# A change to a kernel

A Trainium2 kernel in Tile. Each change is traced through the code before it is run; then its result is given, and at the end why.

## The inputs

From the reference program:

~~~python
D_MODEL = 1024
BATCH = 1
SEQ = 256
DEPTH = 2
HEAD_DIM = 64
A_HEADS = 8
A_KV = 2
B_HEADS = 8
B_KV = 2
C_HEADS = 16
D_FF = 2816
GRID_W = 64
Q_BLOCK = 128
WINDOW = 128
NA_KH = 8
NA_KW = 16
ROPE_THETA = 10000.0
EPS = 1e-6
EVEN_IN = (A_HEADS + 2 * A_KV + B_HEADS + 2 * B_KV) * HEAD_DIM
EVEN_OUT = (A_HEADS + B_HEADS) * HEAD_DIM
ODD_IN = 3 * C_HEADS * HEAD_DIM
ODD_OUT = C_HEADS * HEAD_DIM
NEG_INF = -1e30
kernel_name = "hybrid_axial_window_neighbourhood_encoder"
_drawn_inputs = setup_inputs
def setup_inputs(seed: int = 0) -> dict:
    key = jax.random.key(seed)
    ks = iter(jax.random.split(key, 32))
    f32 = jnp.float32
    n_even = (DEPTH + 1) // 2
    n_odd = DEPTH // 2
    def w(shape, fan_in):
        return jax.random.normal(next(ks), shape, f32) * (fan_in ** -0.5)
    def gain(shape):
        return 1.0 + 0.1 * jax.random.normal(next(ks), shape, f32)
    return {
        "x": jax.random.normal(next(ks), (BATCH, SEQ, D_MODEL), f32),
        "ffn1_norm": gain((DEPTH, D_MODEL)),
        "ffn1_w_gate": w((DEPTH, D_MODEL, D_FF), D_MODEL),
        "ffn1_w_up": w((DEPTH, D_MODEL, D_FF), D_MODEL),
        "ffn1_w_down": w((DEPTH, D_FF, D_MODEL), D_FF),
        "mix_norm": gain((DEPTH, D_MODEL)),
        "ffn2_norm": gain((DEPTH, D_MODEL)),
        "ffn2_w_gate": w((DEPTH, D_MODEL, D_FF), D_MODEL),
        "ffn2_w_up": w((DEPTH, D_MODEL, D_FF), D_MODEL),
        "ffn2_w_down": w((DEPTH, D_FF, D_MODEL), D_FF),
        "even_w_in": w((n_even, D_MODEL, EVEN_IN), D_MODEL),
        "a_q_norm": gain((n_even, HEAD_DIM)),
        "a_k_norm": gain((n_even, HEAD_DIM)),
        "b_sink": 0.5 * jax.random.normal(next(ks), (n_even, B_HEADS), f32),
        "even_w_out": w((n_even, EVEN_OUT, D_MODEL), EVEN_OUT),
        "odd_w_qkv": w((n_odd, D_MODEL, ODD_IN), D_MODEL),
        "c_rel_bias": 0.1 * jax.random.normal(next(ks), (n_odd, C_HEADS, 2 * NA_KH - 1, 2 * NA_KW - 1), f32),
        "odd_w_out": w((n_odd, ODD_OUT, D_MODEL), ODD_OUT),
        "final_norm": gain((D_MODEL,)),
    }
def setup_inputs(seed=0):
    import zlib
    import numpy as np
    out = dict(_drawn_inputs(seed))
    spreads = {}
    factors = {'a_q_norm': 7.02, 'a_k_norm': 7.752, 'b_sink': 42.889, 'c_rel_bias': 3.317}
    for name, (base, spread) in spreads.items():
        noise = np.random.default_rng([zlib.crc32(name.encode()), seed]).standard_normal(out[name].shape)
        drawn = base * np.exp(spread * noise) if base else spread * noise
        out[name] = __import__('jax').numpy.asarray(drawn.astype(out[name].dtype))
    for name, factor in factors.items():
        out[name] = (out[name] * factor).astype(out[name].dtype)
    return out
~~~

## The kernel

This version passes the check below. Parts that the changes do not touch are left out, as marked.

~~~python
from contextlib import ExitStack
from functools import partial
import numpy as np
import concourse.bass as bass
import concourse.tile as tile
from concourse import mybir
F32 = mybir.dt.float32
F32R = mybir.dt.float32r
BF16 = mybir.dt.bfloat16
U16 = mybir.dt.uint16
AF = mybir.ActivationFunctionType
ALU = mybir.AluOpType
AX = mybir.AxisListType
PSUM = bass.MemoryType.PSUM
P = 128
T = 256
NT = 2
D = 1024
KD = D // P
FF = 2816
HD = 64
GRID_W = 64
ROWS = T // GRID_W
EPS = 1e-6
THETA = 10000.0
NEG = -1e30
SCALE = HD ** -0.5
FF_CHUNKS = [512, 512, 512, 512, 512]
FF_MIXED = 256
DOWN = {
# ... lines 31 to 35 left out
FIT = {"wp": 7, "sum": 3}
RAWS = 3
RATE = {0: 0.6, 2: 0.68, 3: 0.51, 5: 0.68}
DOWN_RATE = {0: 1.24, 2: 1.38, 3: 1.32, 5: 1.2}
ENDS = {0: [0.43, 0], 2: [0.4, 1], 3: [0.34, 3], 5: [0.26, 2]}
EVEN_RATE = [0.38, 0.48, 0.48, 0.48, 0.5]
ODD_RATE = [0.51, 0.41, 0.51, 0.49, 0.51, 0.39, 0.49, 0.51]
HELD = 2
X_WAIT = 5
R_WAIT = 3
GLU_WAIT = 6
TURN_WAIT = [1, 16]
SUMS_WAIT = [6, 2]
SILU_WAIT = [3, 4, 2]
NAT_WAIT = 2
ROPE_WAIT = [3, 3]
KB_WAIT = {
# ... lines 53 to 55 left out
KA_WAITS = [[1, 6], [0, 5]]
QA_WAIT = [9, 9]
ROWS, ROWS_WAIT = 4, 30
BIAS_WAIT, BIAS_GAP = 4, [0, 3]
EVEN_GAP = {
# ... lines 61 to 63 left out
ODD_GAP = [[7, 4, 4, 4, 4, 4, 4, 4], [3, 3, 5, 3, 3, 3, 5, 4]]
EVEN_WAITS = {
# ... lines 66 to 68 left out
ODD_WAITS = [
# ... lines 70 to 72 left out
SEVEN = {
# ... lines 74 to 78 left out
AHEAD_RATE = {
# ... lines 80 to 84 left out
SEVEN_RATE = {
# ... lines 86 to 90 left out
SEVEN_WAIT = {
# ... lines 92 to 96 left out
SEVEN_GAP = {
# ... lines 98 to 102 left out
WARM = 6
FILL = [1, 2]
SQ_WAIT = [4, 8]
AHEAD_START = 8
FIRST = [1, 1, 2, 2, 2]
FILLER = 112
HALF = [slice(0, HD), slice(HD, P)]
ROW = 224
BANKS = {"pj": 2, "s": 3, "o": 1, "tp": 2}
ORDERED = {
    mybir.EngineType.PE, mybir.EngineType.Activation, mybir.EngineType.DVE, mybir.EngineType.SP, mybir.EngineType.Pool
}
class Split:
    def __init__(self, raw, uses, last=False, narrow=False, kind="wp", then=None):
        self.raw, self.last, self.narrow, self.kind, self.then = raw, last, narrow, kind, then
        n = raw.shape[1]
        self.left = sum(uses[i % len(uses)] for i in range(n))
        self.parts, self.made = None, 0
    def step(self):
        return 1 if self.narrow else self.raw.shape[1]
class Piece:
    def __init__(self, split, i):
        self.split, self.i, self.w = split, i, split.raw.shape[-1]
def constants():
    f = np.float32
    def angles(pos, dim):
        inv = f(THETA) ** (-np.arange(0, dim, 2, dtype=f) / f(dim))
        a = pos.astype(f)[:, None] * inv[None, :]
        return np.cos(a), np.sin(a)
# ... lines 132 to 158 left out
def pairs(stage):
    return [({"p": "plain", "s": "strassen"}[o[0]], int(o[1:])) for o in DOWN[stage].split()]
class Stage:
    def __init__(self, n):
        self.n, self.hT, self.r = n, [[], []], [None, None]
class Trunk:
    def __init__(self, ctx, tc, a, out):
        self.ctx, self.tc, self.nc, self.a, self.out = ctx, tc, tc.nc, a, out
        pool = lambda name, bufs, **kw: ctx.enter_context(tc.tile_pool(name=name, bufs=bufs, **kw))
# ... lines 168 to 174 left out
        self.rate = RATE[0]
        self.tasks, self.last, self.last_v = [], [], [[], []]
        self.units, self.whole, self.queue, self.due, self.half = self.plan(), [], [], 0, None
        self.live = {kind: 0 for kind in FIT}
        self.ahead = len(FIRST) - RAWS
        self.hts = {}
    def name(self, s):
        self.n += 1
        return f"{s}_{self.n}"
    def bank(self, tag):
        return self.acc.tile([P, 512], F32, tag=tag, name=self.name(tag), bufs=BANKS[tag])
    def t(self, shape, tag, bufs=1, dtype=F32):
        return self.ph.tile(shape, dtype, tag=tag, name=self.name(tag), bufs=bufs)
    def little(self, shape, tag, bufs=1):
        return self.two.tile(shape, F32, tag=tag, name=self.name(tag), bufs=bufs)
    def phase(self, body, *args):
        with self.tc.tile_pool(name=self.name("phase"), bufs=1, reuse_waits="tile") as self.ph:
            body(*args)
    def spawn(self, gen, wait=0):
        task = [wait, gen]
        self.tasks.append(task)
        return task
    def start(self, gen):
        task = self.spawn(gen)
        self.step(task)
        return task
    def step(self, task):
        try:
            task[0] = next(task[1])
        except StopIteration:
            self.tasks.remove(task)
            task[1] = None
    def finish(self, task):
        while task[1] is not None:
            self.tick(False)
    def tick(self, supply=True):
        self.low()
        for task in list(self.tasks):
            task[0] -= 1
            if task[0] <= 0 and task[1] is not None:
                self.step(task)
        if supply:
            self.due += self.rate
            n = self.whole[0].step() if self.whole else 1
            if self.due >= n and self.room():
                self.due = min(self.due - n, n)
                self.supply()
    def room(self):
        if not self.whole:
            return False
        split = self.whole[0]
        return split.made > 0 or self.live[split.kind] < FIT[split.kind]
    def plan(self):
        a = self.a
        def columns(w2d, spans, units=None, kind="narrow"):
            w = sum(n for _, n in spans)
            k = 0
            for nk in units or (4, 4):
                pieces, o = [], 0
                for c0, n in spans:
                    src = w2d[k * P : (k + nk) * P, c0 : c0 + n].rearrange("(k p) n -> p k n", p=P)
                    pieces.append(((slice(0, P), slice(0, nk), slice(o, o + n)), src))
                    o += n
                yield pieces, nk, w, [2], kind
                k += nk
        def ffn(n, l, stage):
            c0 = 0
            for ci, w in enumerate(FF_CHUNKS):
                first = stage == 0 and c0 == 0
                if ci in SEVEN[stage]:
                    for k in range(0, KD, 2):
                        pieces = []
                        for i, name in enumerate(("_w_gate", "_w_up")):
                            src = a[n + name][l][k * P : (k + 2) * P, c0 : c0 + w].rearrange("(k p) n -> p k n", p=P)
                            pieces.append(((slice(0, P), slice(0, 2), slice(i * w, i * w + w)), src))
                        yield pieces, 2, D, [2], "strassen" if k >= KD - 2 * SEVEN[stage][ci] else "wide"
                    c0 += w
                    continue
# ... lines 253 to 255 left out
            for k in range(0, KD, 4):
                pieces = []
                for i, name in enumerate(("_w_gate", "_w_up")):
                    src = a[n + name][l][k * P : (k + 4) * P, c0 : c0 + FF_MIXED].rearrange("(k p) n -> p k n", p=P)
                    pieces.append(((slice(0, P), slice(0, 4), slice(i * FF_MIXED, (i + 1) * FF_MIXED)), src))
                yield pieces, 4, 2 * FF_MIXED, [2], "wide"
            for i, (kind, pair) in enumerate(pairs(stage)):
                src = a[n + "_w_down"][l][2 * pair * P : 2 * (pair + 1) * P, :].rearrange("(k p) n -> p k n", p=P)
                uses = [2, 3 if stage == 5 and i >= len(pairs(stage)) - HELD else 2]
                yield [(slice(0, P), src)], 2, D, uses, "wide" if kind == "plain" else kind
        def even():
            w_in, w_out = a["even_w_in"][0], a["even_w_out"][0]
            for spans in ([(512, 256), (1280, 256)], [(768, 512)], [(0, 512)]):
                yield from columns(w_in, spans)
            for g in (1, 0):
                for nh in range(2):
                    pieces = []
                    for s in range(2):
                        r0 = g * 512 + s * 256
                        src = w_out[r0 : r0 + 256, nh * 512 : nh * 512 + 512].rearrange("(j p) n -> p j n", p=HD)
                        pieces.append((slice(64 * s, 64 * s + 64), src))
                    yield pieces, 4, 512, [2], "narrow"
        def odd():
            w_qkv, w_out = a["odd_w_qkv"][0], a["odd_w_out"][0]
            for g in range(2):
                for i in (1, 0, 2):
                    yield from columns(w_qkv, [(i * D + g * 512, 512)])
            for g in range(2):
                for nh in range(2):
                    src = w_out[g * 512 : g * 512 + 512, nh * 512 : nh * 512 + 512].rearrange("(j p) n -> p j n", p=P)
                    yield [(slice(0, P), src)], 4, 512, [2], "narrow"
# ... lines 287 to 292 left out
    def load(self):
        unit = next(self.units, None)
        if unit is None:
            return
        pieces, nk, w, uses, kind = unit
        if nk * w > 512:
            raw = self.raw.tile([P, nk, w], F32, tag="raw", name=self.name("raw"))
        else:
            raw = self.t([P, nk, w], "raw", 2)
        for sl, src in pieces:
            self.nc.sync.dma_start(raw[sl], src)
        halves = lambda t: t.rearrange("p (a w) -> p a w", a=2)
# ... lines 305 to 309 left out
    def coming(self, splits):
        self.whole += splits
        self.queue += [Piece(split, i) for split in splits for i in range(split.raw.shape[1])]
# ... lines 313 to 317 left out
        def all_sums():
            two = splits[2].raw = self.t([P, 2, 512], "two")
            add(two, second[:, 1:2, :].to_broadcast([P, 2, 512]), halves(flat[:, 512:1536]))
            add(b12, two[:, 1, :], b22)
            add(b11, b12, b21)
# ... lines 323 to 329 left out
    def supply(self):
        self.low()
        if not self.whole:
            return
        split = self.whole[0]
        _, a, w = split.raw.shape
        if split.parts is None:
            if split.kind == "wp":
                split.parts = [self.wp.tile([P, 2, 512], F32R, tag=n, name=self.name(n)) for n in ("hi", "lo")]
# ... lines 339 to 348 left out
    def low(self):
# ... lines 350 to 354 left out
        self.low_part(lo[:, sl], split.raw[:, sl], hi[:, sl])
        if split.then is not None:
            split.then()
            split.then = None
        if split.last and sl.stop == split.raw.shape[1]:
            if self.ahead:
                self.ahead -= 1
            else:
                self.load()
    def take(self, n):
        while len(self.queue) < n:
            self.load()
        got, self.queue = self.queue[:n], self.queue[n:]
        return got
    def mm(self, ps, lh, piece, first, last, sl=slice(None), on=False):
        split = piece.split
        while split.made <= piece.i:
            self.supply()
        if self.half is not None and self.half[0] is split and self.half[1].stop > piece.i:
            self.low()
        (h, l), (wh, wl) = lh, (t[:, piece.i, sl] for t in split.parts)
        mm = partial(self.nc.tensor.matmul, skip_group_check=on)
        mm(ps, h, wh, start=first, stop=False)
        mm(ps, h, wl, start=False, stop=False)
        mm(ps, l, wh, start=False, stop=last)
        split.left -= 1
        self.live[split.kind] -= split.left == 0
        self.tick()
    def high_part(self, hi, src):
        self.nc.scalar.activation(hi, src, AF.Copy)
    def low_part(self, lo, src, hi):
        self.nc.vector.tensor_tensor(lo, src, hi.bitcast(F32), op=ALU.subtract)
    def rstd(self, ss, n, width):
        nc = self.nc
        v = self.two.tile([P, 16], F32, tag="var", name=self.name("var"))
        nc.vector.tensor_scalar(v[:, :n], ss, 1.0 / width, EPS, op0=ALU.mult, op1=ALU.add)
        r = self.two.tile([P, 16], F32, tag=f"rstd{n}", name=self.name("rstd"), bufs=4)
        nc.gpsimd.tensor_tensor(r[:, :n], v[:, :n], self.mhalf[:, :n], op=ALU.pow)
        return r
    def row_rstd(self, tt, dest):
        nc = self.nc
        ss = self.two.tile([P, 2], F32, tag="ss", name=self.name("ss"))
        for i in range(2):
            sq = self.one.tile([P, 512], F32, tag="sq", name=self.name("sq"))
            nc.scalar.activation(sq, self.x[tt][:, i * 512 : i * 512 + 512], AF.Square, accum_out=ss[:, i : i + 1])
            yield 1
        s = self.two.tile([P, 1], F32, tag="s1", name=self.name("s1"))
        nc.vector.tensor_tensor(s, ss[:, 0:1], ss[:, 1:2], op=ALU.add)
        dest[tt] = self.rstd(s, 1, D)[:, 0:1]
    def part_h(self, tb, tt, i, k, j):
        if (i, tt) not in self.hts:
            self.hts[i, tt] = [self.one.tile([P, KD, P], F32R, tag=f"hT{tt}{p}", name=self.name(f"t{p}")) for p in "hl"]
        hi, lo = (t[:, k, :] for t in self.hts[i, tt])
        gain = self.gains[:, i * KD + k : i * KD + k + 1]
        self.nc.scalar.activation(hi, tb[:, j * P : j * P + P], AF.Copy, scale=gain)
        return hi, lo
    def part_l(self, tb, tt, i, k, j, hl):
        gain = self.gains[:, i * KD + k : i * KD + k + 1]
        self.nc.vector.scalar_tensor_tensor(
            hl[1], tb[:, j * P : j * P + P], gain, hl[0].bitcast(F32), op0=ALU.mult, op1=ALU.subtract
        )
    def prepare(self, tt, i, half, dest):
        nc = self.nc
        tb = self.bank("tp")
        for j in range(4):
            b = half * 4 + j
            nc.tensor.transpose(tb[:, j * P : (j + 1) * P], self.x[tt][:, b * P : (b + 1) * P], self.ident)
        yield 1
        his = [self.part_h(tb, tt, i, half * 4 + j, j) for j in range(4)]
        yield 1
        for j, hl in enumerate(his):
            self.part_l(tb, tt, i, half * 4 + j, j, hl)
        dest += his
    def ready(self, tt):
        while len(self.now.hT[tt]) < KD:
            self.tick(False)
        return self.now.hT[tt]
    def rstd_of(self, tt):
        while self.now.r[tt] is None:
            self.tick(False)
        return self.now.r[tt]
    def turned(self, src, n=4):
        tb = self.bank("tp")
        for i in range(n):
            self.nc.tensor.transpose(tb[:, i * P : (i + 1) * P], src[:, i * P : (i + 1) * P], self.ident)
        return tb
    def turned_over(self, m, w):
        two = self.t([P, 512], "turned", 3)
        planes, back = (t.bitcast(U16)[:, : 2 * w] for t in (two, m))
        self.nc.scalar.copy(planes.rearrange("p (h c) -> p h c", h=2), back.rearrange("p (c h) -> p h c", h=2))
        yield TURN_WAIT[0]
        self.nc.sync.dma_start_transpose(back.rearrange("p (j t) -> p j t", t=P), planes)
        yield TURN_WAIT[1]
        self.nc.scalar.copy(planes.rearrange("p (c h) -> p h c", h=2), back.rearrange("p (h c) -> p h c", h=2))
        yield 1
        return two
    def split_psum(self, tb, n, tag, dest):
        hi = self.t([P, n, P], f"{tag}h", 1, F32R)
        lo = self.t([P, n, P], f"{tag}l", 1, F32R)
        flat = lambda t: t.rearrange("p a b -> p (a b)")
        self.high_part(flat(hi), tb[:, : n * P])
        yield 1
        self.low_part(flat(lo), tb[:, : n * P], flat(hi))
        dest += [(hi[:, i, :], lo[:, i, :]) for i in range(n)]
    def stack_q(self, tb, tag, bufs, dest):
        X = [self.t([P, 4 * P], f"{tag}{s}", bufs, F32R) for s in range(2)]
        for s in range(2):
            self.high_part(X[s][HALF[s]], tb[HALF[s]])
        yield 1
        for s in range(2):
            self.low_part(X[s][HALF[1 - s]], tb[HALF[s]], X[s][HALF[s]])
        dest += [[X[s][:, b * P : b * P + P] for s in range(2)] for b in range(4)]
    def stack_k(self, tb, Z, X):
        for s in range(2):
            self.high_part(Z[s][HALF[s]], tb[HALF[s]])
        yield 1
        for s in range(2):
            self.nc.gpsimd.tensor_copy(X[s][HALF[1 - s]], Z[s][HALF[s]].bitcast(F32))
            self.low_part(X[s][HALF[s]], tb[HALF[s]], Z[s][HALF[s]])
    def keys_tiles(self, shape, name, bufs=1):
        Z, X = ([self.t(shape, f"{name}{kind}{s}", bufs, F32R) for s in range(2)] for kind in "zx")
        for s in range(2):
            self.nc.gpsimd.memset(Z[s][HALF[1 - s]].bitcast(F32), 0.0)
        return Z, X
    def project(self, hT, pieces, tag):
        ps = self.bank(tag)
        n = len(pieces)
        for k in range(n):
            self.mm(ps[:, : pieces[k].w], hT[k], pieces[k], k == 0, k == n - 1)
        return ps
    def add_to_x(self, tt, sl, ps, scale, last=True):
        nxt = self.next
        if nxt.n < 6:
            yield 1
        x = self.x[tt][:, sl.start : sl.start + ps.shape[-1]]
        self.nc.vector.scalar_tensor_tensor(x, ps, scale, x, op0=ALU.mult, op1=ALU.add)
        if last:
            self.after(tt, sl, nxt)
    def first_gates(self, W):
        nc, now = self.nc, self.now
        ps = [self.bank("s") for _ in range(NT)]
        turned = []
        def turn(j):
            banks = [self.bank("pj" if j % 2 else "tp") for _ in range(NT)]
            for tt in range(NT):
                if j + tt == 1 and j == 0:
                    self.warm(FILL[0])
                for i in range(2):
                    k = 2 * j + i
                    nc.tensor.transpose(banks[tt][:, i * P : i * P + P], self.x[tt][:, k * P : k * P + P], self.ident)
            return banks
        def parts(j, banks):
            for tt in range(NT):
                now.hT[tt] += [self.part_h(banks[tt], tt, 0, 2 * j + i, i) for i in range(2)]
            for i in range(2):
                self.supply()
                for tt in range(NT):
                    self.part_l(banks[tt], tt, 0, 2 * j + i, i, now.hT[tt][2 * j + i])
                self.low()
        parts(0, turn(0))
        self.warm(FILL[1])
        self.due = -AHEAD_START * RATE[0]
        for tt in range(NT):
            self.spawn(self.row_rstd(tt, now.r), SQ_WAIT[tt])
        for j in range(KD // 2):
            if j + 1 < KD // 2:
                banks = turn(j + 1)
                parts(j + 1, banks)
            for k in (2 * j, 2 * j + 1):
                for tt in range(NT):
                    self.mm(ps[tt], now.hT[tt][k], W[k], k == 0, k == KD - 1)
        return ps
    def ffn(self):
        nc = self.nc
        self.rate = RATE[self.now.n]
        gT = [{}, {}]
        down = pairs(self.now.n)
        tasks = []
        paired = {2 * pair: [] for kind, pair in down if kind == "strassen"}
        sums = {}
        def silu(tt, w, g, s):
            yield 1
            nc.scalar.activation(s[:, :w], g[:, :w], AF.Silu, scale=self.rstd_of(tt))
        def glu(tt, f0, w, u, s):
            yield 1
            m = self.t([P, 512], "glu", 3)
            nc.vector.scalar_tensor_tensor(m[:, :w], u[:, :w], self.now.r[tt], s[:, :w], op0=ALU.mult, op1=ALU.mult)
            self.spawn(transposed(tt, f0, w, m), GLU_WAIT)
        def transposed(tt, f0, w, m):
            n = w // P
            tb = yield from self.turned_over(m, w)
            pairs = [f for f in range(f0, f0 + n) if f in paired and f + 1 < f0 + n]
            parts = []
            for f in pairs:
                yield from quarters(tt, f, tb, f - f0)
            if tt == 1 and f0 + n - 2 in pairs:
                n -= 1
            yield from self.split_psum(tb, n, f"g{tt}_{f0}_", parts)
            for j, part in enumerate(parts):
                gT[tt][f0 + j] = part
            for f in pairs if tt == 1 else []:
                yield from sums_of(f)
        def quarters(tt, f, tb, at):
            block = lambda i: tb[:, (at + i) * P : (at + i + 1) * P]
            if tt == 0:
                paired[f] = self.t([P, 4, P], "quarters")
                nc.scalar.activation(paired[f][:, 0:2, :].rearrange("p a b -> p (a b)"), tb[:, at * P : (at + 2) * P], AF.Copy)
                return
            q = paired[f]
            nc.scalar.activation(q[:, 2, :], block(0), AF.Copy)
            yield 1
            nc.vector.tensor_tensor(
                q[:, 3:1:-1, :], block(1).unsqueeze(1).to_broadcast([P, 2, P]), q[:, 1:3, :], op=ALU.subtract
            )
        def sums_of(f):
            k = paired[f]
            nc.vector.tensor_tensor(k[:, 1, :], k[:, 2, :], k[:, 1, :], op=ALU.subtract)
            nc.vector.tensor_tensor(k[:, 0, :], k[:, 1, :], k[:, 0, :], op=ALU.add)
            yield SUMS_WAIT[0]
            hi, lo = (self.t([P, 4, P], f"k{f}{p}", 1, F32R) for p in "hl")
            self.high_part(hi, k)
            yield SUMS_WAIT[1]
            self.low_part(lo, k, hi)
            sums[f] = [(hi[:, i, :], lo[:, i, :]) for i in (3, 2, 1, 0)]
        K = []
        sevens = SEVEN[self.now.n]
        most = max(sevens.values())
        def x_sums():
            yield SEVEN_WAIT[self.now.n]
            gap = SEVEN_GAP[self.now.n]
            X = []
            for tt in range(NT):
                while len(self.now.hT[tt]) < KD:
                    yield 1
                x = self.t([P, 2, 512], ("shi", "slo")[tt], FIT["sum"], F32R).bitcast(F32)
                X.append(x.rearrange("p a (k t) -> p (a k) t", t=P)[:, : 2 * most, :])
                hi, lo = (t.bitcast(F32)[:, KD - 2 * most :, :] for t in self.hts[self.now.n, tt])
                nc.vector.tensor_tensor(X[tt], hi, lo, op=ALU.add)
# ... lines 593 to 596 left out
            ]:
                nc.vector.tensor_tensor(o, x, y, op=op)
                yield gap
            places = [(f"g0_{sum(FF_CHUNKS[:ci]) // P}_", FF_CHUNKS[ci] // P) for ci in range(max(sevens), len(FF_CHUNKS))]
            places += [(f"k{f}", 4) for f in sorted(paired, reverse=True)]
            for (tag, n), k in zip(places, (k0, k1, k2, k3)):
# ... lines 603 to 605 left out
                self.low_part(lo, k, hi)
                K.append([(hi[:, q, :], lo[:, q, :]) for q in range(most)])
        def seven_gates(f0, w, pairs7):
            while len(K) < 4:
                self.tick(False)
            self.rate = SEVEN_RATE[self.now.n]
            h, M, c = self.now.hT, {}, {}
            op = nc.vector.tensor_tensor
            def copy():
                yield 1
                c["m"] = self.t([P, 512], "glu", 3)
                nc.scalar.activation(c["m"], M["1"], AF.Copy)
            def common():
                yield 1
                while "m" not in c:
                    yield 1
                w = self.t([P, 512], "silu", 2)
                op(w, M["6"], c["m"], op=ALU.add)
                yield 1
                y = self.t([P, 512], "glu", 3)
                op(y, M["5"], w, op=ALU.subtract)
                yield 1
                nc.vector.scalar_tensor_tensor(w, M["7"], -1.0, w, op0=ALU.mult, op1=ALU.add)
                c["y"], c["w"] = y, w
            def first_gate():
                yield 1
                while "m" not in c:
                    yield 1
                s = self.t([P, 512], "silu", 2)
                op(s, M["00"], c["m"], op=ALU.add)
                yield SILU_WAIT[0]
                nc.scalar.activation(s, s, AF.Silu, scale=self.now.r[0])
                c["s"] = s
            def up(tt, o, u, s):
                nc.vector.scalar_tensor_tensor(o, u, self.now.r[tt], s, op0=ALU.mult, op1=ALU.mult)
                self.spawn(transposed(tt, f0, w, o), GLU_WAIT)
                yield 1
            def rest():
                yield 1
                while "s" not in c or "w" not in c:
                    yield 1
                y, z, m = c["y"], c["w"], c["m"]
                op(y, M["01"], y, op=ALU.add)
                yield 1
                tasks.append(self.start(up(0, y, y, c["s"])))
                yield 1
                op(m, M["10"], z, op=ALU.add)
                yield 1
                op(z, M["5"], z, op=ALU.subtract)
                yield 1
                if "11" in M:
                    op(z, M["11"], z, op=ALU.add)
                yield SILU_WAIT[1]
                nc.scalar.activation(m, m, AF.Silu, scale=self.now.r[1])
                yield SILU_WAIT[2]
                tasks.append(self.start(up(1, m, z, m)))
            def product(name, lh, piece, first, last):
                self.mm(M[name], lh, piece, first, last)
            n7 = KD // 2 - pairs7
            M.update((name, self.bank(tag)) for name, tag in [("00", "s"), ("01", "s"), ("10", "s")])
            if n7:
                M["11"] = self.bank("o")
            for q in range(KD // 2):
                k, first, last = 2 * q, q == n7, q == KD // 2 - 1
                if q < n7:
                    pieces = self.take(4)
                    for i in range(2):
                        for n, piece in enumerate(pieces[2 * i : 2 * i + 2]):
                            for tt in range(NT):
                                product(f"{tt}{n}", h[tt][k + i], piece, k + i == 0, tt == n == 1 and i == 1 and q + 1 == n7)
                    continue
                b11, b21, b22, t7, t5, t8, t6 = self.take(7)
                if first:
                    for task in tasks:
                        self.finish(task)
                    M.update((name, self.bank(tag)) for name, tag in [("1", "pj"), ("5", "pj"), ("7", "tp")])
                    M["6"] = self.bank("tp" if n7 else "o")
                j = q - (KD // 2 - most)
                product("1", h[0][k + 1], b11, first, last)
                if last:
                    self.start(copy())
                product("00", h[0][k], b21, q == 0, last)
                if last:
                    tasks.append(self.start(first_gate()))
                product("01", K[0][j], b22, q == 0, last)
                product("7", K[3][j], t7, first, last)
                product("5", K[2][j], t5, first, last)
                product("10", h[1][k], t8, q == 0, last)
                product("6", K[1][j], t6, first, last)
            self.start(common())
            tasks.append(self.start(rest()))
        f0 = 0
        self.spawn(x_sums())
        for ci, w in enumerate(FF_CHUNKS):
            if ci in sevens:
                seven_gates(f0, w, sevens[ci])
                f0 += w // P
                continue
            self.rate = (AHEAD_RATE if ci + 1 in sevens else RATE)[self.now.n]
            tags = ["pj", "s", "s", "pj"] if ci - 1 in sevens else ["s", "s", "pj", "pj"]
            G = self.take(KD)
            S = []
            if self.now.n + ci == 0:
                both = self.first_gates(G)
            for tt in range(NT):
                g = both[tt] if self.now.n + ci == 0 else self.project(self.ready(tt), G, tags[tt])
                S.append(self.t([P, 512], "silu", 2))
                self.start(silu(tt, w, g, S[tt]))
            U = self.take(KD)
            for tt in range(NT):
                u = self.project(self.now.hT[tt], U, tags[NT + tt])
                tasks.append(self.start(glu(tt, f0, w, u, S[tt])))
            f0 += w // P
        w, V = FF_MIXED, self.take(KD)
        for tt in range(NT):
            both = self.project(self.now.hT[tt], V, "s")
            s = self.t([P, 512], "silu", 2)
            self.start(silu(tt, w, both, s))
            tasks.append(self.start(glu(tt, f0, w, both[:, w:], s)))
        W = {}
        parts = [[slice(0, 512), slice(512, 1024)] for _ in range(NT)]
        if self.next.n == 6:
            self.last_gain = self.t([P, D], "last_gain")
            self.nc.sync.dma_start(self.last_gain, self.a["final_norm"].partition_broadcast(P))
            parts[1] = [slice(0, 512), slice(512, 896), slice(896, 1024)]
        Y = [[self.bank(("o", "pj")[i] if tt == 0 else "s") for i in range(2)] for tt in range(NT)]
        begun = set()
        def use(f, tt, sl, last=False, to=None):
            while f not in gT[tt]:
                self.tick(False)
            i = sl.start // 512
            at = slice(sl.start % 512, (sl.stop - 1) % 512 + 1)
            if to is not None:
                self.mm(to, gT[tt][f], W[f][i], f == held[0], last, at)
                return
            self.mm(Y[tt][i][:, at], gT[tt][f], W[f][i], (tt, i) not in begun, last, at)
            begun.add((tt, i))
        M = {}
        def seven(pair, first, last):
            b11, b21, b22, t7, t5, t8, t6 = self.take(7)
            if first:
                for task in tasks:
                    self.finish(task)
                self.rate = DOWN_RATE[self.now.n]
            f = 2 * pair
            while f not in sums:
                self.tick(False)
            def temp(name, tag, lh, piece):
                if first:
                    M[name] = self.bank(tag)
                self.mm(M[name], lh, piece, first, last)
            d3, d1, d2, d4 = sums[f]
            temp("1", "pj", gT[0][f + 1], b11)
            self.mm(Y[0][0], gT[0][f], b21, False, False)
            self.mm(Y[0][1], d4, b22, False, False)
            temp("7", "tp", d3, t7)
            temp("5", "s", d1, t5)
            self.mm(Y[1][0], gT[1][f], t8, False, False)
            temp("6", "tp", d2, t6)
        def combine():
            op = nc.vector.scalar_tensor_tensor
            x = lambda tt, i: self.x[tt][:, i * 512 : i * 512 + 512]
            more = lambda o, y: nc.vector.tensor_tensor(o, o, y, op=ALU.add)
            yield 1
            c = self.t([P, 512], "silu", 2)
            nc.scalar.activation(c, M["1"], AF.Copy, scale=0.5)
            op(x(0, 0), M["1"], 0.5, x(0, 0), op0=ALU.mult, op1=ALU.add)
            yield 1
            v = self.t([P, 512], "silu", 2)
            op(v, M["6"], 0.5, c, op0=ALU.mult, op1=ALU.add)
            yield 1
            w = self.t([P, 512], "glu", 3)
            op(w, M["7"], -0.5, v, op0=ALU.mult, op1=ALU.add)
            yield 1
            y = self.t([P, 512], "silu", 2)
            op(y, M["5"], 0.5, v, op0=ALU.mult, op1=ALU.subtract)
            yield 1
            more(x(0, 1), y)
            z = self.t([P, 512], "glu", 3)
            yield 1
            op(z, M["5"], 0.5, w, op0=ALU.mult, op1=ALU.subtract)
            yield 1
            more(x(1, 0), w)
            yield 1
            more(x(1, 1), z)
        order = [i for i, (kind, _) in enumerate(down) if kind == "strassen"]
        for i, (kind, pair) in enumerate(down[:-HELD]):
            if kind == "strassen":
                seven(pair, i == order[0], i == order[-1])
                if i == order[-1]:
                    self.start(combine())
                    self.rate, self.due = ENDS[self.now.n]
                continue
            for f in (2 * pair, 2 * pair + 1):
# ... lines 800 to 806 left out
        held = [f for _, pair in down[-HELD:] for f in (2 * pair, 2 * pair + 1)]
        for f in held:
            W[f] = self.take(2)
        for tt in range(NT):
            for sl in parts[tt]:
                to = self.bank("tp")[:, : sl.stop - sl.start] if sl.start > 512 else None
                for f in held:
                    use(f, tt, sl, f == held[-1], to)
                self.start(self.add_to_x(tt, sl, Y[tt][sl.start // 512] if to is None else to, 0.5))
    def attend(self, qT, has_q, kT, v, has_v, tag, dest, gap, waits, norm, sink=None, bias=None, scale=None):
        nc = self.nc
        pT, sums, exs = {}, {}, {}
        def pair(tt, b0, s):
# ... lines 820 to 824 left out
            S = self.scores(tt, b0, s, qT(tt), kT, sink is not None)
            yield next(wait)
            src, m, by = self.maxima(S, tt, b0, s, sink, bias, scale)
            if e is not None:
                nc.gpsimd.tensor_tensor(e[:, s, :], sink[:, s * 4 + b0 : s * 4 + b0 + 2], m, op=ALU.add)
            yield next(wait)
            p = self.exps(src, m, by, sums[tt, b0][:, s, :])
            if e is not None:
                nc.scalar.activation(e[:, s, :], e[:, s, :], AF.Exp)
            self.normalise(p, sums[tt, b0][:, s, :], None if e is None else e[:, s, :], norm)
# ... lines 835 to 843 left out
            O = self.bank("o")[:, : 2 * P]
            while not has_v():
                yield 1
            self.weigh(O, b0, v, pT[tt, b0, 0], pT[tt, b0, 1])
            yield next(wait)
            yield from self.split_psum(O, 2, f"{tag}{tt}{b0}", dest[tt])
        for tt in range(NT):
            for b0 in (0, 2):
                for s in range(2):
                    while not has_q(tt, b0):
                        yield 1
                    self.start(pair(tt, b0, s))
                    yield gap[tt * 4 + b0 + s]
        while len(dest[NT - 1]) < 4:
            yield 1
    def weigh(self, O, b0, v, *pT):
        for i in range(2):
            for kc in range(2):
                for s in range(2):
                    self.nc.tensor.matmul(
                        O[64 * s : 64 * s + 64, i * P : i * P + P],
                        v(b0 + i, s, kc),
                        pT[s][:, i, kc, :],
                        start=(kc == 0),
                        stop=(kc == 1),
                    )
    def scores(self, tt, b0, s, qT, kT, masked):
        nc = self.nc
        S = self.bank("s").rearrange("p (h k) -> p h k", h=2)
        for i in range(2):
            q, (kz, kx) = qT[b0 + i][s], kT(b0 + i)
            nc.tensor.matmul(S[:, i, :], q, kz[s], start=True, stop=False)
            nc.tensor.matmul(S[:, i, :], q, kx[s], start=False, stop=not masked)
            if masked:
                far = 1 - tt
                nc.tensor.matmul(S[:, i, far * P : far * P + P], self.ident16, self.far[tt], start=False, stop=True)
        return S
    def maxima(self, S, tt, b0, s, sink, bias, scale):
        nc = self.nc
        m = self.little([P, 2], "m", 6)
        src, by = S, [1.0, 1.0]
        if bias is None:
            nc.vector.tensor_reduce(m, S, axis=AX.X, op=ALU.max, negate=True)
        else:
            grid = lambda t: t.rearrange("p (m k) -> p m k", k=GRID_W)
            src = self.t([P, 2, T], "p", 4)
            for i in range(2):
                nc.vector.tensor_tensor_reduce(
                    grid(src[:, i, :]), grid(S[:, i, :]), bias(tt, b0 + i, s), 1.0, NEG, ALU.add, ALU.max, m[:, i : i + 1]
                )
            mm = m
            m = self.little([P, 2], "m2", 6)
            nc.vector.tensor_scalar(m, mm, -1.0, None, op0=ALU.mult)
        if scale is not None:
            by = scale(tt, b0, s)
            mm = m
            m = self.little([P, 2], "m2", 6)
            nc.vector.tensor_tensor(m, mm, by, op=ALU.mult)
            by = [by[:, i : i + 1] for i in range(2)]
        if sink is not None:
            sk = sink[:, s * 4 + b0 : s * 4 + b0 + 2]
            mm = m
            m = self.little([P, 2], "m2", 6)
            nc.vector.scalar_tensor_tensor(m, sk, -1.0, mm, op0=ALU.mult, op1=ALU.min)
        return src, m, by
    def exps(self, src, m, by, sums):
        nc = self.nc
        p = self.t([P, 2, T], "p", 4) if src.space == PSUM else src
        for i in range(2):
            nc.scalar.activation(
                p[:, i, :], src[:, i, :], AF.Exp, bias=m[:, i : i + 1], scale=by[i], accum_out=sums[:, i : i + 1]
            )
        return p
    def normalise(self, p, sums, e, eng):
        nc = self.nc
        if e is not None:
            tot = self.little([P, 2], "tot", 6)
            nc.vector.tensor_tensor(tot, sums, e, op=ALU.add)
            sums = tot
        r = self.little([P, 2], "r", 6)
        nc.vector.reciprocal(r, sums)
        for i in range(2):
            eng.tensor_scalar(p[:, i, :], p[:, i, :], r[:, i : i + 1], 1.0, op0=ALU.mult, op1=ALU.mult)
    def transposed(self, p):
        nc = self.nc
        tb = self.bank("tp")
        for i in range(2):
            for kc in range(2):
                o = (i * 2 + kc) * P
                nc.tensor.transpose(tb[:, o : o + P], p[:, i, kc * P : kc * P + P], self.ident)
        return tb
    def rope(self, eng, dst, x, heads, axial, C, S, r=None):
# ... lines 936 to 938 left out
        def times(o, i, t):
            if r is None:
                eng.tensor_tensor(o, i, t, op=ALU.mult)
            else:
                eng.scalar_tensor_tensor(o, i, r, t, op0=ALU.mult, op1=ALU.mult)
# ... lines 944 to 956 left out
    def squares(self, x, n, r):
        sq = self.t([P, n, HD], f"sq{n}", 2)
        flat = lambda t: t.rearrange("p a b -> p (a b)")
        self.nc.scalar.activation(flat(sq), flat(x), AF.Square, scale=r)
        return sq
    def head_rstd(self, sq, n):
        ss = self.little([P, n], f"ssq{n}", 2)
        self.nc.vector.tensor_reduce(ss, sq, axis=AX.X, op=ALU.add)
        return self.rstd(ss, n, HD)[:, :n]
    def even(self, sink):
# ... lines 967 to 978 left out
        by = [None, None]
        made = {"a": [], "b": []}
        def keys(g, tt, ps):
# ... lines 982 to 995 left out
            yield KB_WAIT[g][tt]
            tb = self.bank("tp")
            nc.tensor.transpose(tb[:, :P], flat(kr), self.ident)
            yield 1
# ... lines 1000 to 1019 left out
        def heads(g):
            return self.attend(
                lambda tt: qT[g][tt],
                lambda tt, b0: len(made[g]) > 2 + tt and all(task[1] is None for task in made[g][: 3 + tt]),
                lambda b: kT[g],
                lambda b, s, kc: vv[g][kc][:, s * HD : s * HD + HD],
# ... lines 1026 to 1033 left out
            )
        def both():
            yield from heads("b")
            yield from heads("a")
        self.rate = next(rates)
        W = self.take(KD)
        for tt in range(NT):
            ps = self.project(self.ready(tt), W, "s")
            for g in "ba":
                made[g].append(self.start(keys(g, tt, ps)))
        attention = None
        for g in "ba":
            self.rate = next(rates)
            W = self.take(KD)
            for tt in range(NT):
                ps = self.project(self.now.hT[tt], W, "pj")
                made[g].append(self.start(queries(g, tt, ps)))
                if attention is None:
                    attention = self.start(both())
        self.out_proj([oT["b"], oT["a"]], attention, rates)
    def out_proj(self, oT, attention, rates):
        for g in range(2):
            self.rate = next(rates)
            W = self.take(8)
            for tt in range(NT):
                ps = [self.bank("pj") for _ in range(2)]
                for half in range(2):
                    while len(oT[g][tt]) < 2 * half + 2:
                        self.tick(False)
                    for nh in range(2):
                        for k in (2 * half, 2 * half + 1):
                            self.mm(ps[nh], oT[g][tt][k], W[nh * 4 + k], k == 0, k == 3)
                        if half == 1:
                            sl = slice(nh * 512, nh * 512 + 512)
                            self.start(self.add_to_x(tt, sl, ps[nh], 1.0, g == 1))
        self.finish(attention)
    def fetch_row(self, rel, n):
        row = self.row_pool.tile([P, 2, ROW], F32, tag="rows", name=self.name("rows"), bufs=ROWS)
        for j in range(2):
            off = 2 * n * 465 + (5 - j) * 31 - 48
            src = bass.AP(rel.tensor, rel.offset + off, [[1, 64], [465, 2], [1, 5 * 31 + 64]])
            self.nc.sync.dma_start(row[64 * j : 64 * j + 64, :, 0 : 5 * 31 + 64], src)
        self.rows.append(row)
    def first_rows(self, rel):
        for n in range(ROWS):
            yield ROWS_WAIT
            self.fetch_row(rel, n)
    def bias_tables(self, rel, tables, read):
        nc = self.nc
        yield BIAS_WAIT
        for n in range(8):
            while n >= 5 and read[n - 5] < 4 or n == 4 and read[1] < 2:
                yield 1
            bias = self.t([P, 2, 6, GRID_W], "bias", 5)
            for i in range(2):
# ... lines 1089 to 1092 left out
                if i == 0:
                    yield BIAS_GAP[n // 4]
            tables.append(bias)
            if n + ROWS < 8:
                self.fetch_row(rel, n + ROWS)
            yield BIAS_GAP[n // 4]
    def odd(self, rel):
# ... lines 1100 to 1105 left out
        def bias(g, tt, b, s):
            read[4 * g + b] += 1
            return tables[4 * g + b][:, s, 2 - 2 * tt : 6 - 2 * tt, ::-1]
        def natural(i, tt, ps, dst):
            yield 1
            r = self.rstd_of(tt)
            if i == 0 and rs[tt] is None:
                rs[tt] = self.little([P, 1], f"rs{tt}")
                nc.vector.tensor_scalar(rs[tt], r, SCALE, None, op0=ALU.mult)
# ... lines 1115 to 1125 left out
        def values(tt, ps, vv):
            yield 1
            v = self.t([P, 512], f"ov{tt}", 2)
            nc.scalar.activation(v, ps, AF.Copy, scale=self.now.r[tt])
            vv.append(v)
        def heads(g, qT, kT, vv):
            return self.attend(
                lambda tt: qT[tt],
                lambda tt, b0: (
                    len(made[g]) > 2 + tt
                    and all(task[1] is None for task in made[g][: 3 + tt])
                    and len(tables) > 4 * g + b0 + 1
                ),
                lambda b: [[t[:, b, :] for t in tiles] for tiles in kT],
                lambda b, s, kc: vv[kc][:, (2 * b + s) * HD : (2 * b + s + 1) * HD],
                lambda: len(vv) == NT,
                f"ot{g}_",
                oT[g],
# ... lines 1144 to 1147 left out
            )
        def both():
            yield from groups[0]
            while len(groups) == 1:
                yield 1
            yield from groups[1]
        for g in range(2):
# ... lines 1155 to 1157 left out
            for i in (1, 0, 2):
                self.rate = next(rates)
                W = self.take(KD)
                for tt in range(NT):
                    ps = self.project(self.ready(tt), W, "pj")
                    if i == 2:
                        self.start(values(tt, ps, vv))
                        continue
                    dst = qT[tt] if i == 0 else kT
                    made[g].append(self.start(natural(i, tt, ps, dst)))
                if i == 0:
                    groups.append(heads(g, qT, kT, vv))
                    if g == 0:
                        attention = self.start(both())
        self.out_proj(oT, attention, rates)
    def after(self, tt, sl, nxt):
        nc = self.nc
        if nxt.n < 6:
            half = sl.start // 512
            self.spawn(self.prepare(tt, nxt.n, half, nxt.hT[tt]), X_WAIT)
            if half == 1:
                self.spawn(self.row_rstd(tt, nxt.r), R_WAIT)
# ... lines 1180 to 1184 left out
        v = self.two.tile([P, 1], F32, tag="last_v", name=self.name("v"), bufs=6)
        if (tt, h) in ((0, 1), (1, 0)):
            nc.scalar.activation(sq, x[:, sl], AF.Square, scale=D ** -0.5, accum_out=v)
        else:
            so_far = self.last_v[1][-1] if tt else EPS
            if tt and sl.start == 512:
                nc.vector.tensor_scalar(so_far, so_far, EPS, None, op0=ALU.add)
            nc.vector.tensor_tensor_reduce(sq[:, :w], x[:, sl], x[:, sl], 1.0 / D, so_far, ALU.mult, ALU.add, v)
        self.last_v[tt].append(v)
        if not tt:
            nc.gpsimd.tensor_tensor(self.last[0][:, half], x[:, half], gain[:, half], op=ALU.mult)
        elif not h:
            a, b = self.last_v[0]
            nc.vector.tensor_scalar(a, b, a, None, op0=ALU.add)
# ... lines 1199 to 1205 left out
    def last_r(self, v):
        r = self.two.tile([P, 1], F32, tag="last_r", name=self.name("r"))
        self.nc.gpsimd.tensor_tensor(r, v, self.mhalf[:, 0:1], op=ALU.pow)
        return r
    def rows_out(self, tt, r, scaled):
        y = self.last[tt]
        self.nc.scalar.activation(y[:, scaled], y[:, scaled], AF.Copy, scale=r)
        out = self.out.rearrange("b s d -> (b s) d")[tt * P : tt * P + P, :]
        for queue, part in ((self.nc.sync, slice(512, D)), (self.nc.scalar, slice(0, 512))):
            queue.dma_start(out[:, part], y[:, part])
    def next_stage(self):
        self.now, self.next = self.next, Stage(self.next.n + 1)
    def tables(self):
        nc = self.nc
        yield 30
        self.tab = self.even_pool.tile([P, NT, 6, HD], F32, tag="tab", name="tab")
        nc.sync.dma_start(self.tab, self.a["c_tab"].rearrange("p (t i d) -> p t i d", t=NT, i=6))
        m16 = self.even_pool.tile([P, 4 * P], BF16, tag="m16", name="m16")
        nc.gpsimd.tensor_copy(m16[:, 0:P], self.ident)
        far = self.even_pool.tile([P, 2 * P], F32, tag="far", name="far")
# ... lines 1226 to 1231 left out
        gq = self.even_pool.tile([P, 2, HD], F32, tag="gq", name="gq")
        nc.sync.dma_start(gq[:, 0, :], self.a["a_q_norm"][0].partition_broadcast(P))
        nc.sync.dma_start(gq[:, 1, :], self.a["a_k_norm"][0].partition_broadcast(P))
        self.gtab = self.even_pool.tile([P, NT, 4, HD], F32, tag="gtab", name="gtab")
        nc.gpsimd.tensor_scalar(gq[:, 0, :], gq[:, 0, :], SCALE, 1.0, op0=ALU.mult, op1=ALU.mult)
        for tt in range(NT):
# ... lines 1238 to 1247 left out
    def run(self):
        nc, a, one = self.nc, self.a, self.one
        zeros = one.tile([P, 512], F32, tag="sq", name="zeros")
        nc.vector.memset(zeros, 0.0)
        zero16 = zeros.bitcast(BF16)[:, 0:512]
        nothing = self.bank("o")
        def warm(n):
            for _ in range(n):
                nc.tensor.matmul(nothing, zero16[:, :P], zero16, start=True, stop=True)
# ... lines 1257 to 1260 left out
        mats = self.mats = one.tile([P, 2 * P], F32, tag="mats", name="mats")
# ... lines 1262 to 1264 left out
        self.x = [one.tile([P, D], F32, tag=f"x{tt}", name=f"x{tt}") for tt in range(NT)]
        xin = a["x"].rearrange("b s d -> (b s) d")
        def load_x(queue, c0, c1):
            for tt in range(NT):
                queue.dma_start(self.x[tt][:, c0:c1], xin[tt * P : tt * P + P, c0:c1])
        self.next = Stage(0)
        def first():
# ... lines 1272 to 1274 left out
            nc.scalar.activation(warm, zeros[:, 0:1], AF.Silu)
            for n in range(len(FIRST)):
                if n == 1:
                    load_x(nc.sync, 256, 512)
# ... lines 1279 to 1284 left out
        with self.tc.tile_pool(name="tables", bufs=1, reuse_waits="tile") as self.even_pool:
# ... lines 1286 to 1291 left out
        with self.tc.tile_pool(name="rows", bufs=1, reuse_waits="tile") as self.row_pool:
# ... lines 1293 to 1299 left out
_INS = [
# ... lines 1301 to 1304 left out
def kernel(**inputs):
# ... lines 1306 to 1314 left out
    for n, v in {**given, **fixed}.items():
        arrays[f"in_{n}"] = v
        args[n] = nc.dram_tensor(f"in_{n}", v.shape, mybir.dt.from_np(v.dtype), kind="ExternalInput").ap()
    out = nc.dram_tensor("out_0", (1, T, D), F32, kind="ExternalOutput").ap()
# ... lines 1319 to 1324 left out
~~~

## The check

Each version is built for the chip and then run in the instruction-level simulator with its race detector on. The run must end, and the outputs must be finite and agree with the reference within bounds. A version can fail by a data race, a semaphore race, a deadlock, NaN or inf, wrong values, a read of memory that it has not written, or a refusal by the build. The simulator fills memory that was never written with NaN and refuses most reads of bytes that still belong to an earlier tile. Tile gives a tile its slot at its first write; tiles of one tag take their slots in the order in which the code first writes them, while other ready work may be reordered; a deadlock over slots is found when the kernel is built.

## Change 1, to the kernel above

~~~diff
--- before.py
+++ after.py
@@ -482,6 +482,13 @@
         for k in range(n):
             self.mm(ps[:, : pieces[k].w], hT[k], pieces[k], k == 0, k == n - 1)
         return ps
+    def project_both(self, pieces, tags):
+        ps = [self.bank(tag) for tag in tags]
+        n = len(pieces)
+        for k in range(n):
+            for tt in range(NT):
+                self.mm(ps[tt], self.now.hT[tt][k], pieces[k], k == 0, k == n - 1)
+        return ps
     def add_to_x(self, tt, sl, ps, scale, last=True):
         nxt = self.next
         if nxt.n < 6:
@@ -707,21 +714,23 @@
             S = []
             if self.now.n + ci == 0:
                 both = self.first_gates(G)
+            if self.now.n + ci and ci:
+                both = self.project_both(G, tags[:NT])
             for tt in range(NT):
-                g = both[tt] if self.now.n + ci == 0 else self.project(self.ready(tt), G, tags[tt])
+                g = both[tt] if self.now.n + ci == 0 or ci else self.project(self.ready(tt), G, tags[tt])
                 S.append(self.t([P, 512], "silu", 2))
                 self.start(silu(tt, w, g, S[tt]))
             U = self.take(KD)
+            both = self.project_both(U, tags[NT:])
             for tt in range(NT):
-                u = self.project(self.now.hT[tt], U, tags[NT + tt])
-                tasks.append(self.start(glu(tt, f0, w, u, S[tt])))
+                tasks.append(self.start(glu(tt, f0, w, both[tt], S[tt])))
             f0 += w // P
         w, V = FF_MIXED, self.take(KD)
+        both = self.project_both(V, ["s", "s"])
         for tt in range(NT):
-            both = self.project(self.now.hT[tt], V, "s")
             s = self.t([P, 512], "silu", 2)
-            self.start(silu(tt, w, both, s))
-            tasks.append(self.start(glu(tt, f0, w, both[:, w:], s)))
+            self.start(silu(tt, w, both[tt], s))
+            tasks.append(self.start(glu(tt, f0, w, both[tt][:, w:], s)))
         W = {}
         parts = [[slice(0, 512), slice(512, 1024)] for _ in range(NT)]
         if self.next.n == 6:
~~~

### Trace

1. Hunks in order.
- A new method `project_both(pieces, tags)` opens two PSUM banks and alternates `tt` inside `k`, three matmuls per call of `mm`.
- In the chunk loop, gates with `ci > 0` use `project_both(G, tags[:NT])`. The selector becomes `both[tt] if self.now.n + ci == 0 or ci`.
- Up products use `project_both(U, tags[NT:])`. Both `glu` tasks are then started together.
- The mixed chunk uses `project_both(V, ["s", "s"])`, then starts silu 0, glu 0, silu 1, glu 1.
- Touched: bank tags "s" (3) and "pj" (2), tile tags "silu" (2), "glu" (3), "turned" (3), and the tick at which each task emits.

2. Selector and names. For `n == 0, ci == 0`, `both` comes from `first_gates` and is read in the tt loop before `both = self.project_both(U, ...)` rebinds it. For `n > 0, ci == 0`, the conditional takes `project(self.ready(tt), ...)`. For `ci > 0`, `both` is fresh. `self.now.hT[tt][k]` is complete by then, because gates have been projected for both tiles. Shapes are `[P, 512]` throughout, and `both[tt][:, w:]` with `w = 256` is the old slice. No index fault here.

3. Accumulation. Two groups are open at once, each `start=True` at k == 0. Do they share a zero region? `bank` gives each a tile `[P, 512]` F32, which is 2 KiB and a whole bank. The Trainium skill's PSUM page limits the clear by `first_mm` to that bank and its quadrants, so neither group clears the other's bits. The use count also stays at two per piece, matching `[2]`.

4. PSUM slots after a Strassen gate chunk. The tags are then `["pj", "s", "s", "pj"]`. The G pair needs the slots of M["1"] and M["00"]. `copy()` emits one tick after its product and `first_gate` one tick after its own, both before the chunk ends. The U pair comes 16 ticks later, after `rest` has read M["01"] and M["5"]. No bank cycle is found.

5. Now the tile tags, by tick. `mm` ends in one `self.tick()`, and `take` and `supply` do not tick. Consider the last regular chunk, ci = 4, followed by the mixed chunk. Is ci = 4 regular? `SEVEN` is left out, so the passing code's timing decides. If it were Strassen, `up(0)` would emit at tick 4 of V and `up(1)` at 13. Their "turned" tiles would be first written at 10 and 19, and the first is not copied back until 27. The old mixed chunk writes its "turned" tiles at 15 and 23, which makes four live tiles on three slots at tick 23, with ACT releases behind. The passing code could not build so, hence ci = 4 is regular.

6. Count for the old code, with tick 1 being the first tick of V. Chunk 4's glu 0 emitted at -7 (U for tt 1 takes eight ticks) and glu 1 at 1. `self.spawn(transposed(...), GLU_WAIT)` with 6 puts the planes copies at -1 and 7. `TURN_WAIT = [1, 16]` puts the DMA transposes at 0 and 8, and the copies back at 16 and 24. Mixed glus emitted at 9 and 17, with planes copies at 15 and 23. At 23 the tile of chunk 4, tt 0 had been copied back at 16 and split soon after, so three slots held.

7. Count for the new code. Chunk 4's two glus are both started after all of U, so both emit at tick 1. The spawned tasks are decremented at ticks 2 to 7, and both planes copies come at 7. The DMAs come at 8, and after `yield TURN_WAIT[1]` the copies back come at 24. V takes 16 ticks. Both mixed glus are then started and emit at 17, in the order silu 0, glu 0, silu 1, glu 1. Their `transposed` tasks step at 23.

8. "turned", `self.t([P, 512], "turned", 3)`. At tick 7 two tiles are first written. At tick 23 mixed tt 0 takes the third slot, and mixed tt 1 makes its first write with `self.nc.scalar.copy(planes..., back...)`. It needs one of chunk 4's slots. Those tiles are still to be rewritten by `nc.scalar.copy` at tick 24, then read by `split_psum`'s `high_part` on ScalarE at 25 or later. So an ACT instruction at 23 needs a release that depends on ACT instructions at 24 and after. `ORDERED` lists Activation, and its use is in lines left out. If ACT keeps code order, this is a cycle.

9. "glu", `self.t([P, 512], "glu", 3)`. Chunk 4's m0 and m1 hold two slots from tick 1 until their copies back at 24. At 17 mixed m0 takes the third, and mixed m1's first write on VectorE needs a slot released by an ACT copy at 24. The ACT planes copy at 23 reads mixed m1. Thus ACT at 23 waits for DVE at 17, which waits for ACT at 24: a second cycle. In the old code m0's copy back was at 16, one tick before the request at 17.

10. Could ticks in the gap differ? Chunk 4 and the mixed chunk both count from the same V loop: 16 + 1 + 6 = 23 against 1 + 6 + 1 + 16 = 24. `rstd_of` returns at once this late. After V, the down projection ticks with each matmul or with `tick(False)`, and both move all tasks alike. Nothing shifts one task against another.

11. Would the order be rescued if other ready ACT work could pass? Then the copies back of chunk 4 could go ahead, since they depend only on DMA transposes emitted at 8. That needs the ACT queue reordered. The tight spacing of the passing counts (16 before 17) and the `ORDERED` set speak against it.

12. "silu" with two slots. Chunk 4's S tiles are released by the glus at tick 1, and mixed silus write at 17. Regular to regular: "turned" lives from 7 to about 28, and the next planes copies come at 39. Those spots are fine.

13. Weighing: arithmetic, shapes and PSUM bits hold. The pairing delays tt 0's glu by eight ticks, while the mixed chunk's second glu does not move. So four "glu" tiles and four "turned" tiles are wanted on three slots, with the releases behind the waiting instruction on ACT. This occurs in the first ffn stage on every schedule that keeps queue order. The forecast is a slot deadlock found at build.

Verdict before the run: it deadlocks (chance of passing: 8 in 100).

### Result

The version deadlocked.

~~~text
DeadlockException: Deadlock detected!
Tile glu_279_1273 (needed by I-1274, InstTensorScalarPtr from kernel.py::548) is waiting for a slot of tag 'glu' of pool 'phase_3' (bufs=3); all of that tag's slots are held by glu_257_1180, glu_258_1182, glu_278_1270.
If the tiles on a line above must be live at the same time, raise bufs= for their tag or give some of them another tag.
  line 1328, in kernel: with tile.TileContext(nc, schedule_with_timeline_sim=True) as tc, ExitStack() as ctx:
~~~

## Trying a fix

Steps 7 and 9 found it. In the message glu_257_1180 and glu_258_1182 are chunk 4's pair, glu_278_1270 is mixed tile 0, and the waiting glu_279_1273 is mixed tile 1. The repair brings the pair's copies back before tick 17, which also cures step 8's "turned".

~~~diff
--- before.py
+++ after.py
@@ -439,5 +439,5 @@
             self.nc.tensor.transpose(tb[:, i * P : (i + 1) * P], src[:, i * P : (i + 1) * P], self.ident)
         return tb
-    def turned_over(self, m, w):
+    def turned_over(self, m, w, wait=TURN_WAIT[1]):
         two = self.t([P, 512], "turned", 3)
         planes, back = (t.bitcast(U16)[:, : 2 * w] for t in (two, m))
@@ -445,5 +445,5 @@
         yield TURN_WAIT[0]
         self.nc.sync.dma_start_transpose(back.rearrange("p (j t) -> p j t", t=P), planes)
-        yield TURN_WAIT[1]
+        yield wait
         self.nc.scalar.copy(planes.rearrange("p (c h) -> p h c", h=2), back.rearrange("p (h c) -> p h c", h=2))
         yield 1
@@ -550,5 +550,6 @@
         def transposed(tt, f0, w, m):
             n = w // P
-            tb = yield from self.turned_over(m, w)
+            late = f0 >= sum(FF_CHUNKS[:-1]) // P
+            tb = yield from self.turned_over(m, w, TURN_WAIT[1] // 2 if late else TURN_WAIT[1])
             pairs = [f for f in range(f0, f0 + n) if f in paired and f + 1 < f0 + n]
             parts = []
~~~

For chunk 4 and the mixed chunk the wait is 8, so chunk 4's copies back come at 16, before the requests at 17, and its "turned" tiles are split before 23. Mixed copies back come at 32, as tile 0's did before change 1, so `combine` finds its slots. Pairing and slot counts stay. Tile 1's splits and sums now come eight ticks earlier; the risk lies in tags shared through left-out lines, or in another shortage hidden in a later stage. Chance of passing: 80 in 100.

The patched version passed the check.

The run confirms that the build no longer deadlocks and that the outputs agree in the simulator; the patched version was not run on a chip. The patch cures the fault: chunk 4's copies back are emitted at tick 16, before the writes at 17, with all pairing and every `bufs` kept. It gives up eight ticks of distance between DMA transpose and copy back in the last two chunks. The shorter wait for the mixed chunk was not tested alone. The repair's bound of tick 17 is enough but stricter than this cycle asks: one of the copies back of chunk 4 has to stand ahead of the one of ACT's planes copies at 23 that is the reader of the waiting "glu" tile. That `combine` and the later stages find their slots rests partly on left-out lines and on the passing run.

## Why change 1 failed

A request for a rotating slot deadlocks if every release that could serve it stands behind the waiting tile's own reader on an engine kept in code order. The release may be emitted after the request, as long as nothing that it waits for waits for that request. The rule comes from three "glu" slots, first writes in code order, and an ACT order that the result bears out. Before the change, tile 0's glu at -7 put its copy back at 16, one tick ahead of the request at 17.

On a chip. The build stops while the instructions are being ordered, so no program exists and nothing reaches a chip.

The trace in hindsight. Step 9 decided it, on the counts of steps 6 and 7. Step 8's fourth "turned" tile at 23 also recounts, but the message names only "glu"; in the patched version chunk 4's tiles are split before 23. Step 5 inferred from the passing timing that the last full chunk is regular, and the message's paired names fit this. Step 11 leaned on `ORDERED`, whose use is left out; the result settles that no reordering rescued the build. The patched version keeps `project_both` at all three places and passes, which supports steps 3, 4 and 12.

To carry over. When work for two tiles is interleaved so that both consumers start together, recount in ticks when each rotating slot is released against the next requests, above all at a boundary to a shorter chunk. Check whether the release sits behind the waiter's own reader on an in-order engine.
